# A change to a kernel

A Trainium2 kernel in Tile. Each change is traced through the code before it is run; then its result is given, and at the end why.

## The inputs

From the reference program:

~~~python
D_MODEL = 1024
BATCH = 1
SEQ = 1024
DEPTH = 1
MIX_WIDTH = D_MODEL
HEAD_DIM = 64
N_HEADS = (MIX_WIDTH // 2) // HEAD_DIM
N_KV_HEADS = 2
ATTN_WIDTH = N_HEADS * HEAD_DIM
KV_WIDTH = N_KV_HEADS * HEAD_DIM
CONV_CH = MIX_WIDTH - ATTN_WIDTH
CONV_GROUPS = CONV_CH // HEAD_DIM
CONV_W = 31
IN_WIDTH = ATTN_WIDTH + 2 * KV_WIDTH + 2 * CONV_CH
Q_BLOCK = 128
GRID_W = 64
ROPE_THETA = 10000.0
ROPE_AXIS_DIM = HEAD_DIM // 2
N_KEYS = 128
N_EXPERTS = N_KEYS * N_KEYS
PEER_HEADS = 8
PEER_DQ = 256
PEER_TOPK = 16
TOKEN_CHUNK = 128
EPS = 1e-6
kernel_name = "hybrid_conv_gqa_peer_encoder"
_drawn_inputs = setup_inputs
def setup_inputs(seed: int = 0) -> dict:
    key = jax.random.key(seed)
    ks = jax.random.split(key, 16)
    f32 = jnp.float32
    nrm = lambda k, shp, sc: jax.random.normal(k, shp, f32) * sc
    return {
        "x": nrm(ks[0], (BATCH, SEQ, D_MODEL), 1.0),
        "norm1_g": 1.0 + nrm(ks[1], (D_MODEL,), 0.02),
        "w_in": nrm(ks[2], (D_MODEL, IN_WIDTH), D_MODEL ** -0.5),
        "q_norm_g": 1.0 + nrm(ks[3], (HEAD_DIM,), 0.02),
        "k_norm_g": 1.0 + nrm(ks[4], (HEAD_DIM,), 0.02),
        "conv_dw": nrm(ks[5], (CONV_W, 1, CONV_CH), CONV_W ** -0.5),
        "conv_b": nrm(ks[6], (CONV_CH,), 0.01),
        "conv_ln_g": 1.0 + nrm(ks[7], (CONV_CH,), 0.02),
        "conv_ln_b": nrm(ks[8], (CONV_CH,), 0.01),
        "w_out": nrm(ks[9], (MIX_WIDTH, D_MODEL), MIX_WIDTH ** -0.5),
        "norm2_g": 1.0 + nrm(ks[10], (D_MODEL,), 0.02),
        "peer_wq": nrm(ks[11], (D_MODEL, PEER_HEADS * PEER_DQ), D_MODEL ** -0.5),
        "peer_keys": nrm(ks[12], (2, N_KEYS, PEER_DQ // 2), (PEER_DQ // 2) ** -0.5),
        "peer_u": nrm(ks[13], (N_EXPERTS, D_MODEL), D_MODEL ** -0.5),
        "peer_v": nrm(ks[14], (N_EXPERTS, D_MODEL), 0.3),
        "final_g": 1.0 + nrm(ks[15], (D_MODEL,), 0.02),
    }
def setup_inputs(seed=0):
    import zlib
    import numpy as np
    out = dict(_drawn_inputs(seed))
    spreads = {}
    factors = {'norm1_g': 3.265,
     'q_norm_g': 8.0,
     'k_norm_g': 8.0,
     'conv_b': 14.269,
     'conv_ln_g': 11.79,
     'conv_ln_b': 23.676,
     'norm2_g': 9.994,
     'final_g': 8.215}
    for name, (base, spread) in spreads.items():
        noise = np.random.default_rng([zlib.crc32(name.encode()), seed]).standard_normal(out[name].shape)
        drawn = base * np.exp(spread * noise) if base else spread * noise
        out[name] = __import__('jax').numpy.asarray(drawn.astype(out[name].dtype))
    for name, factor in factors.items():
        out[name] = (out[name] * factor).astype(out[name].dtype)
    return out
~~~

## The kernel

This version passes the check below. Parts that the changes do not touch are left out, as marked.

~~~python
from contextlib import ExitStack
import ml_dtypes
import numpy as np
import concourse.bass as bass
import concourse.tile as tile
from concourse import mybir
F32 = mybir.dt.float32
F32R = mybir.dt.float32r
BF = mybir.dt.bfloat16
I32 = mybir.dt.int32
U32 = mybir.dt.uint32
AF = mybir.ActivationFunctionType
ALU = mybir.AluOpType
AX = mybir.AxisListType
PSUM = bass.MemoryType.PSUM
RIGHT = "right"
DRAM = bass.MemoryType.DRAM
P = 128
D = 1024
T = 1024
NT = T // P
DC = D // P
NH = 8
HD = 64
CW = 31
PAD = (CW - 1) // 2
NCT = 4
# ... lines 28 to 39 left out
WIN = 2
NVI = 3
NO2 = 2
GPE = 1.4
GCOST = 3.0
KT = 2
GLAST = 1
# ... lines 47 to 54 stand in the diff
KB = 2.6
# ... lines 56 to 68 stand in the diff
    V, A, G, PE, SY = nc.vector, nc.scalar, nc.gpsimd, nc.tensor, nc.sync
    def f(ap):
        return ap.bitcast(F32)
    def bc(ap, n, axis):
        s = list(ap.shape)
        return ap.unsqueeze(axis).to_broadcast(s[:axis] + [n] + s[axis:])
    def row(name):
# ... lines 76 to 80 left out
    const = ctx.enter_context(tc.tile_pool(name="const", bufs=1))
    small = ctx.enter_context(tc.tile_pool(name="small", bufs=4))
    dram = ctx.enter_context(tc.tile_pool(name="dram", bufs=1, space=DRAM))
# ... lines 84 to 89 left out
    def rpow(dst, src, n, scale):
        m = small.tile([P, 16], F32, name="rp")
        G.tensor_scalar(m[:, :n], src, scale, EPS, op0=ALU.mult, op1=ALU.add)
        G.tensor_tensor(dst, m[:, :n], mhalf[:, :n], op=ALU.pow)
    def rms_scale(src, junk):
        ss = small.tile([P, 1], F32, name="ss")
        A.activation(junk, src, AF.Square, accum_out=ss[:])
# ... lines 97 to 99 left out
    def split(hi, lo, src, hi_eng=A, lo_eng=V):
        if hi_eng is A:
            A.copy(hi, src)
        else:
            hi_eng.tensor_copy(hi, src)
        lo_eng.tensor_tensor(lo, src, f(hi), op=ALU.subtract)
    def mm3(ps, ah, al, bh, bl, start, stop):
        PE.matmul(ps, ah, bh, start=start, stop=False)
        PE.matmul(ps, ah, bl, start=False, stop=False)
        PE.matmul(ps, al, bh, start=False, stop=stop)
    with ExitStack() as fr:
        qk = fr.enter_context(tc.tile_pool(name="qk", bufs=1))
        Q = qk.tile([P, NT, NH * HD], F32, name="Q")
        KP = qk.tile([P, 2, T], F32R, name="KP")
        VV = qk.tile([P, NT, 2, 2, HD], F32R, name="VV")
        fold = qk.tile([P, HD], F32, name="fold")
        SY.dma_start(fold[:], I["fold"])
        cw = qk.tile([P, NCT, CW], F32, name="cw")
        cvec = qk.tile([P, 3, NCT], F32, name="cvec")
# ... lines 119 to 146 stand in the diff
            def add(self, gen, key, front=False):
                it = (gen, key)
                self.q.insert(0, it) if front else self.q.append(it)
            def adv(self, n):
                while n > 0 and self.q:
                    if next(self.q[0][0], "end") == "end":
                        left.discard(self.q.pop(0)[1])
# ... lines 154 to 160 stand in the diff
            st.enter_context(tc.manual_schedule())
            g1 = a_.tile([P, D], F32, name="g1", tag="w", bufs=12)
            gq = a_.tile([P, 4, HD], F32, name="gq")
            HT = [[a_.tile([P, 4, 512], F32R, name=f"HT{p}_{i}") for i in range(4)] for p in range(2)]
            raws = {}
            def hT(p, dc, t0, n):
                th, o = divmod(t0, 512)
                return HT[p][th * 2 + dc // 4][:, dc % 4, o:o + n]
# ... lines 169 to 180 left out
            order += [("ag", b) for c in (0, 1) for b in (NCT + c, c)]
            order += [("kv", j) for j in range(2)] + [("q", j) for j in range(4)]
            order += [("ag", b) for b in (NCT + 2, 2)]
            ol = dict(i=0)
            def more(n=1):
                for _ in range(n):
# ... lines 187 to 189 left out
            def prep_a(t):
                h = raws[("x", t)]
                rs = rms_scale(h[:], y[1][:])
                V.scalar_tensor_tensor(h[:], h[:], rs[:], g1[:], op0=ALU.mult, op1=ALU.mult)
            def prep_b(t):
                h = raws.pop(("x", t))
                th, o = divmod(t * P, 512)
                for q4 in range(2):
                    pt = ps.tile([P, 4, P], F32, name="ptA", tag="t", bufs=4)
                    for j in range(4):
                        dc = q4 * 4 + j
                        PE.transpose(pt[:, j, :], h[:, dc * P:(dc + 1) * P], ident[:])
                    split(HT[0][th * 2 + q4][:, :, o:o + P], HT[1][th * 2 + q4][:, :, o:o + P], pt[:])
                more()
            WAG, WQ, PA = {}, {}, {}
            def wsplit_ag(b, lo_eng=V):
                raw = raws.pop(("ag", b))
                hl = [a_.tile([P, DC, P], F32R, name="wag", tag="w", bufs=12) for _ in range(2)]
                split(hl[0][:], hl[1][:], raw[:].rearrange("p (c n) -> p c n", c=DC), lo_eng=lo_eng)
                WAG[b] = hl
                more()
            def wsplit_q(kind, j, lo_eng):
                raw = raws.pop((kind, j))
                hl = [a_.tile([P, D], F32R, name=f"w{kind}{p}{j}", tag="w", bufs=12) for p in range(2)]
                split(hl[0][:], hl[1][:], raw[:], lo_eng=lo_eng)
# ... lines 215 to 237 stand in the diff
                per = D // n
                for dc in range(DC):
                    for s3 in range(3):
                        w = WQ[kind, dc // per][(0, 1, 0)[s3]]
                        PE.matmul(p[:, :n], hT((0, 0, 1)[s3], dc, t * P, P), w[:, dc % per * n:(dc % per + 1) * n],
                                  start=dc == 0 and s3 == 0, stop=dc == DC - 1 and s3 == 2)
# ... lines 244 to 249 left out
            def rope_ld(t):
                r = a_.tile([P, 4, HD], F32, name="rope", tag="rope", bufs=3)
                SY.dma_start(r[:, 0:2, :], I["rope"][t])
                RP[t] = r
            def rope_w(t, g0):
                r = RP[t]
                for cs in range(2):
                    V.tensor_tensor(r[:, 2 + cs, :], r[:, cs, :], gq[:, g0 + cs, :], op=ALU.mult)
            def norm1(t, src, nh, tag):
                sq = a_.tile([P, nh * HD], F32, name="sq", tag=tag, bufs=RH if tag == "h" else 3)
                A.activation(sq[:], src, AF.Square)
                ss = small.tile([P, 10], F32, name="ss10")
                V.tensor_reduce(ss[:, :nh], sq[:].rearrange("p (h d) -> p h d", d=HD), axis=AX.X, op=ALU.add)
                rs10 = small.tile([P, 10], F32, name="rs10")
                rpow(rs10[:, :nh], ss[:, :nh], nh, 1.0 / HD)
                NQ[t, nh] = rs10
            def norm2(t, src, nh, tag, dst):
                rs10 = NQ.pop((t, nh))
                rope = RP[t]
                n = a_.tile([P, nh, HD], F32, name="h", tag=tag, bufs=RH if tag == "h" else 3)
                V.tensor_tensor(n[:], src.rearrange("p (h d) -> p h d", d=HD), bc(rs10[:, :nh], HD, 2), op=ALU.mult)
                t2 = a_.tile([P, nh, HD], F32, name="t2", tag=tag, bufs=RH if tag == "h" else 3)
                for half in range(2):
# ... lines 273 to 275 left out
                    V.tensor_tensor(o, i0, bc(i1, nh, 1), op=ALU.mult)
                G.tensor_tensor(n[:], n[:], bc(rope[:, 2, :], nh, 1), op=ALU.mult)
                G.tensor_tensor(dst, n[:], t2[:], op=ALU.add)
            def k1(t):
                norm1(t, PK[t][:, 0:128], 2, "nk")
                v = PK[t][:, 128:256].rearrange("p (k d) -> p k d", k=2)
                split(VV[:, t, :, 0, :], VV[:, t, :, 1, :], v)
            def k2(t):
                kr = a_.tile([P, 2, HD], F32, name="kr", tag="kr", bufs=2)
                norm2(t, PK.pop(t)[:, 0:128], 2, "nk", kr[:])
                KR[t] = kr
            def k3(t):
                kr = KR.pop(t)
                kd = a_.tile([P, 2, 2, HD], F32, name="kd", tag="kd", bufs=1)
                V.tensor_copy(kd[:], bc(kr[:], 2, 2))
                pk = ps.tile([P, 4, P], F32, name="pk", tag="t", bufs=4)
# ... lines 292 to 294 left out
                A.copy(dst, pk[:, 0:2, :])
                V.tensor_tensor(dst[HD:], pk[HD:, 0:2, :], f(dst[HD:]), op=ALU.subtract)
            def q1(t):
                norm1(t, PQ[t][:], 8, "h")
            def q2(t):
                norm2(t, PQ.pop(t)[:], 8, "h", Q[:, t, :].rearrange("p (h d) -> p h d", d=HD))
# ... lines 301 to 309 left out
            wsplit_ag(7, G)
            prep_a(3)
            prep_b(2)
            wsplit_ag(3, G)
            prep_b(3)
            prep_a(4)
            SY.dma_start(cw[:], I["conv_w"])
            SY.dma_start(cvec[:], I["conv_vec"])
            for j, nm in enumerate(["q_norm_g", "k_norm_g"]):
                a = I[nm]
                SY.dma_start(gq[:, 2 * j, :], row(nm))
                for b4 in range(4):
# ... lines 322 to 347 stand in the diff
                        ag_mm(c, th, k)
                        if c == 0 and th == 1:
                            wsplit_ag(1 + 4 * k)
                        if c == 1 and th == 0:
# ... lines 352 to 370 stand in the diff
            def kb(t):
                k2(t)
                RP.pop(t)
            def qa(t):
                rope_w(t, 0)
                q1(t)
# ... lines 377 to 390 left out
            for t in range(NT):
                q_mm(t)
                if t == 0:
                    ka(NT - 1)
                    kb(NT - 2)
                    k3(NT - 3)
                    kb(NT - 1)
# ... lines 398 to 403 stand in the diff
                if t > 1:
                    q2(t - 2)
                if t + 1 < NT:
                    rope_ld(t + 1)
                if t == 2:
                    wsplit_ag(6, V)
                if t == 4:
                    wsplit_ag(2, V)
            for th in range(2):
                for k in (1, 0):
                    ag_mm(2, th, k)
                    if th == 0 and k == 1:
                        qa(NT - 1)
                        q2(NT - 2)
# ... lines 418 to 431 stand in the diff
        g2p = ExitStack()
        g2 = g2p.enter_context(tc.tile_pool(name="g2p", bufs=1, side=RIGHT)).tile([P, D], F32, name="g2")
        with ExitStack() as st:
# ... lines 435 to 442 stand in the diff
            V.tensor_scalar(chalf[:], cvec[:, 1:3, :], 0.5, None, op0=ALU.mult)
            def layernorm_steps(th):
                vv = small.tile([P, 4], F32, name="vv")
                rv = small.tile([P, 4], F32, name="rv")
                s_ = slice(th * 512, th * 512 + 512)
                yield "p"
                pm = side_bank("pm")
                for c in range(NCT):
                    PE.matmul(pm[:], avg[:], y[c][:, s_], start=c == 0, stop=c == NCT - 1)
                for c in range(NCT):
# ... lines 453 to 456 left out
                for t2 in (0, 2):
                    yield "q"
                    qs = {}
                    for t4 in (t2, t2 + 1):
                        qs[t4] = b_.tile([P, 4, P], F32, name="csq", tag="csq", bufs=2)
                        for c in range(NCT):
                            A.activation(qs[t4][:, c, :], y[c][:, th * 512 + t4 * P:th * 512 + t4 * P + P], AF.Square)
                    yield "p"
                    if t2 == 0:
                        pv = side_bank("pv")
                    for t4 in (t2, t2 + 1):
                        for c in range(NCT):
                            PE.matmul(pv[:, 2 * t4:2 * t4 + 2], qs[t4][:, c, :], ones[:, 0:2], start=c == 0, stop=c == NCT - 1)
# ... lines 470 to 473 left out
                dg = b_.tile([P, 4, P], F32, name="dg", tag="csq", bufs=2)
                for t4 in range(4):
                    V.tensor_scalar(dg[:, t4, :], ident[:], rv[:, t4:t4 + 1], None, op0=ALU.mult)
                yield "p"
                pr = side_bank("pr")
                for t4 in range(4):
                    PE.matmul(pr[:, t4 * P:(t4 + 1) * P], ones[:], dg[:, t4, :], start=True, stop=True)
                for c in range(NCT):
                    if c % 2 == 0:
                        yield "q"
                    V.tensor_tensor(y[c][:, s_], y[c][:, s_], pr[:], op=ALU.mult)
                    G.tensor_scalar(y[c][:, s_], y[c][:, s_], chalf[:, 0, c:c + 1], chalf[:, 1, c:c + 1], op0=ALU.mult, op1=ALU.add)
                aux.append(silu_steps(th))
                if th:
                    aux.append(wo_raws())
            def silu_steps(th):
                s_ = slice(th * 512, th * 512 + 512)
                for c in range(NCT + 1):
                    if c < NCT:
                        m = cm_.tile([P, 512], F32, name="th", tag="cm", bufs=2)
                        A.activation(m[:], y[c][:, s_], AF.Tanh)
                    if c > 0:
                        V.scalar_tensor_tensor(y[c - 1][:, s_], mp[:], 1.0, y[c - 1][:, s_], op0=ALU.add, op1=ALU.mult)
                    mp = m
                    yield
            aux = []
            def aux_adv():
                while aux:
                    if next(aux[0], "end") != "end":
                        return
                    aux.pop(0)
            WO = {}
            def wo_split(c):
                WO[c] = [b_.tile([P, D], F32R, name=f"wo{c}{p}", tag="wo", bufs=8)[:] for p in range(2)]
                split(*WO[c], X[:, 4 + c, :], lo_eng=G)
                x_load(4 + c)
            def x_load(t):
                SY.dma_start(X[:, t, :], I["x"][t * P:(t + 1) * P, :])
            def mms(po, mT, c0, n0, cs):
                for c in cs:
                    mm3(po, mT[0][:, c, :], mT[1][:, c, :], WO[c0 + c][0][:, n0:n0 + 512], WO[c0 + c][1][:, n0:n0 + 512],
                        c == 0, c == 3)
            def mixed():
# ... lines 517 to 531 stand in the diff
                    yield "c"
                    V.tensor_tensor(X[:, t, n0:n0 + 512], X[:, t, n0:n0 + 512], po[:], op=ALU.add)
            def outproj_conv():
                mts, pos = {}, {}
                def mk(t):
                    mts[t] = mixed()
                    for c in range(NCT):
                        split(mts[t][0][:, c, :], mts[t][1][:, c, :], y[c][:, t * P:(t + 1) * P])
                def xadd(t):
                    V.tensor_tensor(X[:, t, :], X[:, t, :], pos.pop(t)[:], op=ALU.add)
                seq = [*range(NG, NT), *range(NG)]
                mk(seq[0])
                for j, t in enumerate(seq):
                    if j + 1 < NT:
                        mk(seq[j + 1])
                    pos[t] = ps.tile([P, D], F32, name="pwo", tag="S", bufs=2)
# ... lines 548 to 550 left out
                    if j:
                        xadd(seq[j - 1])
                        if j < 3:
                            junk = b_.tile([P, T], F32, name="Pm", tag="Pm", bufs=2)
                            RS2[seq[j - 1]] = rms_scale(X[:, seq[j - 1], :], junk[:])
                xadd(seq[-1])
            def wo_raws():
                for c in range(4, 8):
                    yield
                    r = cv.tile([P, D], F32, name="wor", tag="hp", bufs=4)
                    SY.dma_start(r[:], I["w_out"][c])
                    WO[c] = r
            def wo_conv():
                for c in range(4, 8):
                    hl = [PT[p][:, c - 4].rearrange("p a b -> p (a b)") for p in range(2)]
                    split(hl[0], hl[1], WO[c][:], lo_eng=V if c % 2 else G)
                    WO[c] = hl
            units = [(t, h) for t in range(NT) for h in range(NH)]
            NU = len(units)
            QD, qT, Pm_, mo_, sums_, S_ = {}, {}, {}, {}, {}, {}
            pend = []
            convq = []
            side = dict(it=None, ln=0)
# ... lines 574 to 580 stand in the diff
                hit = it[1] == s
                if hit:
                    it[1] = next(it[0], None)
                side["it"] = it if it[1] is not None else None
                return hit
            def qd_copy(g):
                t, h = units[4 * g]
                qd = b_.tile([P, 4, 2, HD], F32, name="qd", tag="qd", bufs=1)
                A.copy(qd[:], bc(Q[:, t, h * HD:(h + 4) * HD].rearrange("p (h d) -> p h d", d=HD), 2, 2))
                QD[g] = qd
            def qt_make(g):
                qd = QD.pop(g)
                pt = ps.tile([P, 4, P], F32, name="ptq", tag="pt", bufs=2)
                for j in range(4):
                    PE.transpose(pt[:, j, :], qd[:, j].rearrange("p a b -> p (a b)"), ident[:])
                qh = b_.tile([P, 4, P], F32R, name="qh", tag="qh", bufs=2)
                ql = b_.tile([P, 4, P], F32R, name="ql", tag="ql", bufs=2)
                split(qh[:], ql[:], pt[:])
                qT[g] = (qh, ql)
            def s_mm(u):
                t, h = units[u]
                kv = h // (NH // 2)
                qh, ql = qT[u // 4]
                S = ps.tile([P, T], F32, name="S", tag="S", bufs=2)
# ... lines 605 to 613 left out
            def s_exp(u):
                t, h = units[u]
                S = S_.pop(u)
                if h == 0:
                    sums_[t] = small.tile([P, NH], F32, name="sums")
                mx = MX.pop(u)
                Pm = b_.tile([P, T], F32, name="Pm", tag="Pm", bufs=2)
                A.activation(Pm[:], S[:], AF.Exp, bias=mx[:], accum_out=sums_[t][:, h:h + 1])
                Pm_[u] = Pm
            PT = [b_.tile([P, 4, NT, P], F32R, name=f"PT{p}") for p in range(2)]
            def p_tr(u, q4):
                Pm = Pm_[u] if q4 == 0 else Pm_.pop(u)
                pt = ps.tile([P, 4, P], F32, name="ptP", tag="pt", bufs=2)
                for j in range(4):
                    PE.transpose(pt[:, j, :], Pm[:, (q4 * 4 + j) * P:(q4 * 4 + j + 1) * P], ident[:])
                split(PT[0][:, u % 4, q4 * 4:q4 * 4 + 4, :], PT[1][:, u % 4, q4 * 4:q4 * 4 + 4, :], pt[:])
            OT = {}
            def pv(u):
                t, h = units[u]
                kv = h // (NH // 2)
                op = ps.tile([P, 2 * P + P], F32, name="ot", tag="op", bufs=1)
                ot = op[:, :2 * P].rearrange("p (a q) -> p a q", a=2)
                for kt in range(NT):
                    for p in range(2):
                        PE.matmul(ot, VV[:, kt, kv].rearrange("p a d -> p (a d)"), PT[p][:, u % 4:u % 4 + 2, kt, :],
                                  start=kt == 0 and p == 0, stop=kt == NT - 1 and p == 1)
                os_ = b_.tile([P, 2, P], F32, name="os", tag="os", bufs=1)
                A.copy(os_[:], ot)
                OT[u] = (op, os_)
            def pfold(u):
# ... lines 644 to 650 stand in the diff
                rz = small.tile([P, 2], F32, name="rz")
                V.reciprocal(rz[:], sums_[t][:, h:h + 2])
# ... lines 653 to 659 stand in the diff
            for t in range(4):
                x_load(t)
            qd_copy(0)
            qt_make(0)
            s_mm(0)
            s_mm(1)
# ... lines 666 to 668 left out
            for u in range(NU + 4):
                g = (u + 4) // 4
                def parts(ch):
                    if ch == "0" and u < NU:
                        p_tr(u, 0)
                    elif ch == "1" and u < NU:
                        p_tr(u, 1)
                    elif ch == "e" and u + 1 < NU:
                        s_exp(u + 1)
                    elif ch == "d" and u % 4 == 0 and 4 * g < NU:
                        qd_copy(g)
                    elif ch == "s" and u + 2 < NU:
                        s_mm(u + 2)
                    elif ch == "m" and u + 2 < NU:
                        s_max(u + 2)
                    elif ch == "q" and u % 4 == 1 and 4 * g < NU and (u + 3) // 4 == g:
                        qt_make(g)
                    elif ch == "v" and u % 2 == 0 and 0 < u <= NU:
                        pv(u - 2)
                    elif ch == "f" and u % 2 == 1 and 1 < u <= NU + 1:
                        pfold(u - 3)
                    elif ch == "p":
# ... lines 691 to 710 stand in the diff
            ct_v.adv(1000)
            ct_p.adv(1000)
            while side["ln"] < 2:
                convq.append(layernorm_steps(side["ln"]))
                side["ln"] += 1
            while convq or aux or 7 not in WO:
# ... lines 717 to 720 left out
            while side["it"] is not None or pend:
# ... lines 722 to 732 left out
    gp = ctx.enter_context(tc.tile_pool(name="gp", bufs=1))
    h_ = ExitStack()
    hp_ = h_.enter_context(tc.tile_pool(name="hnp", bufs=1))
    HN = [hp_.tile([P, DC, TD], F32R, name=f"HN{p}") for p in range(2)]
    rp = h_.enter_context(tc.tile_pool(name="rp", bufs=1))
    QB = rp.tile([P, 3, 512], F32, name="QB")
    uu = h_.enter_context(tc.tile_pool(name="uu", bufs=1))
    ph_ = ExitStack()
    psh = ph_.enter_context(tc.tile_pool(name="psH", bufs=1, space=PSUM))
    u_ = ExitStack()
    tk = u_.enter_context(tc.tile_pool(name="tk", bufs=1))
    up = u_.enter_context(tc.tile_pool(name="up", bufs=1))
    psu = u_.enter_context(tc.tile_pool(name="psU", bufs=1, space=PSUM))
    u_.enter_context(tc.manual_schedule())
# ... lines 747 to 755 left out
    def hnorm_a(t, wp, g2):
        h = wp.tile([P, D], F32, name="hn", tag="hn", bufs=2)
        rs = RS2.pop(t) if t in RS2 else rms_scale(X[:, t, :], h[:])
        V.scalar_tensor_tensor(h[:], X[:, t, :], rs[:], g2[:], op0=ALU.mult, op1=ALU.mult)
        if t < NG:
            A.dma_start(HND[t], h[:])
        return h
    def hnorm_b(t, h):
        dst, o = (HG, t * P) if t < NG else (HN, (t - NG) * P)
        for q4 in range(2):
            pt = psu.tile([P, 4, P], F32, name="ptH", tag="g", bufs=2)
            for j in range(4):
                PE.transpose(pt[:, j, :], h[:, (q4 * 4 + j) * P:(q4 * 4 + j + 1) * P], ident[:])
            split(dst[0][:, q4 * 4:q4 * 4 + 4, o:o + P], dst[1][:, q4 * 4:q4 * 4 + 4, o:o + P], pt[:])
# ... lines 770 to 777 left out
    hb = dict(n=0)
# ... lines 779 to 781 left out
    def wsplit(b):
        if b < len(blocks):
            hi = uu.tile([P, DC, P], F32R, name="wqh", tag="uh", bufs=2)
            lo = uu.tile([P, DC, P], F32R, name="wql", tag="ul", bufs=2)
            split(hi[:], lo[:], wst.pop(("raw", b))[:], lo_eng=V if b < 2 * PH else G)
            wst["w", b] = (hi, lo)
    def wmat(b, s):
        p, blk = blocks[b]
        (src, o, t0, n) = passes[p][s]
# ... lines 791 to 793 left out
        for dc in range(DC):
            mm3(pq[:, :N], hi[:, dc, :], lo[:, dc, :], src[0][:, dc, o * P:o * P + N],
                src[1][:, dc, o * P:o * P + N], dc == 0, dc == DC - 1)
        if s == len(passes[p]) - 1:
            wst.pop(("w", b))
    def wevac(b, s):
# ... lines 800 to 802 left out
        A.copy(qt[:, :N], wst.pop(("pq", b, s))[:, :N])
# ... lines 804 to 812 left out
    def wstore(b, s):
        p, blk = blocks[b]
        (src, o, t0, n) = passes[p][s]
        so = QB[:, 2, :].rearrange("p (t n) -> p t n", n=NK)[:, :n, :]
        A.copy(so, wst.pop(("sp", b, s))[:, :n, :])
        A.dma_start(SD[t0:t0 + n, :, blk, :].rearrange("t p n -> p t n"), so)
        stored[p, s, blk] = clk["t"]
    stored = {}
    clk = dict(t=0.0)
# ... lines 822 to 840 left out
    def top16(items, n):
        rs = []
        for src, vals, idx in items:
            V.max(vals[:, 0:8], src)
        for src, vals, idx in items:
            V.max_index(idx[:, 0:8], vals[:, 0:8], src)
        for src, vals, idx in items:
            r = tk.tile([P, NK], F32, name="mr", tag="mr", bufs=2)
            V.match_replace(r[:, :n], vals[:, 0:8], src, NEG)
            rs.append(r)
        for (src, vals, idx), r in zip(items, rs):
            V.max(vals[:, 8:16], r[:, :n])
        for (src, vals, idx), r in zip(items, rs):
# ... lines 854 to 866 left out
    def topk2(t):
# ... lines 868 to 870 left out
        V.tensor_scalar(xf[:, 0], xf[:, 0], float(NK), None, op0=ALU.mult)
        cs = tk.tile([P, PH, NCAND], F32, name="cs", tag="cs", bufs=1)
        ci = tk.tile([P, PH, NCAND], F32, name="ci", tag="ci", bufs=1)
        for (dst, src) in ((cs, v), (ci, xf)):
            o = 0
            a = 0
            while a < KK:
# ... lines 878 to 881 left out
                G.tensor_tensor(dst[:, :, o:o + na * nb].rearrange("p h (a b) -> p h a b", a=na),
                                bc(src[:, 0, :, a:b], nb, 3), bc(src[:, 1, :, 0:nb], na, 2), op=ALU.add)
# ... lines 884 to 895 left out
        A.activation(d[:], d[:], AF.Exp)
        e = tk.tile([P, PH, KK], F32, name="e", tag="e", bufs=1)
        eqs = {}
        def diff(hd):
            if hd < PH:
                eqs[hd] = tk.tile([P, KK, NCAND], F32, name="eq", tag="eq", bufs=2)
                io = iota[:, :NCAND].unsqueeze(1).to_broadcast([P, KK, NCAND])
                G.tensor_tensor(eqs[hd][:], bc(pf[:, hd, :], NCAND, 2), io, op=ALU.subtract)
# ... lines 904 to 906 left out
        for hd in range(PH):
            eq = eqs.pop(hd)
            V.scalar_tensor_tensor(eq[:], eq[:], 0.0, bc(ci[:, hd, :], KK, 1), op0=ALU.is_equal, op1=ALU.mult)
            V.tensor_reduce(e[:, hd, :], eq[:], axis=AX.X, op=ALU.add)
# ... lines 911 to 913 left out
        V.tensor_reduce(z[:], d[:], axis=AX.X, op=ALU.add)
# ... lines 915 to 917 left out
        g = pool.tile([P, PH * KK], F32, name=f"g{t}" if t < NG else "g", **({} if t < NG else dict(tag="g", bufs=1)))
        V.tensor_tensor(g[:].rearrange("p (h k) -> p h k", h=PH), d[:], bc(rz[:], KK, 2), op=ALU.mult)
        ei = pool.tile([P, PH * KK], I32, name=f"ei{t}" if t < NG else "ei", **({} if t < NG else dict(tag="ei", bufs=1)))
# ... lines 921 to 924 left out
        else:
# ... lines 926 to 931 left out
            V.tensor_tensor(ii, fi[:], fi[:], op=ALU.mult)
# ... lines 933 to 941 left out
            for b in range(4):
                r = slice(b * 32, b * 32 + 32)
                for y, a in enumerate((fi, qi, ii)):
                    A.copy(L[y * 32:y * 32 + 32, b, 0:2, :], a[r, :, :])
                yield HOLD
                for y in range(3):
                    A.copy(L[y * 32:y * 32 + 32, b, 2, :], gs[r, y, :])
# ... lines 949 to 952 left out
    gs_ = dict(g=0, prep=0, ev=0, diff=0)
# ... lines 954 to 964 left out
    def gprep(g):
        d1, d2 = dsq.pop(g)
        o2 = gb.tile([P, 4, NK], F32, name="o2", tag="o2", bufs=NO2)
        A.activation(o2[:], d2[:], AF.Relu, bias=1.0)
        o1 = gb.tile([P, 4, NK], F32, name="o1", tag="o1", bufs=2)
        A.activation(o1[:], d1[:], AF.Relu)
# ... lines 971 to 977 left out
    def gevac(g):
        pg = gps.pop(g)
        b, q = divmod(g, TB // 4)
        if q == 0:
            gblk[b] = [gb.tile([P, NK // GQ, TB], F32, name="gblk", tag="gblk", bufs=NGB) for _ in range(GQ)]
        w = NK // GQ
        for k in range(GQ):
            A.copy(gblk[b][k][:, :, q * 4:q * 4 + 4].rearrange("p i t -> p t i"), pg[:, :, k * w:k * w + w])
        if q == TB // 4 - 1:
            for k in range(GQ):
                A.dma_start(GD[b, :, k * w:k * w + w, :], gblk[b][k][:])
            gblk.pop(b)
    class Gather:
        def __init__(self):
# ... lines 992 to 997 left out
            self.ps = None
# ... lines 999 to 1010 left out
        def to_psum(self, ps):
            self.ps = ps
            if self.nc < self.limit:
                ph, t, k = self.seq[self.nc]
                if k:
                    A.copy(ps, X[:, t, :] if ph else self.h(t))
        def issue(self):
            ph, t, k = self.seq[self.ni]
            if self.slots is None:
                rows = [rp.tile([P, NG, D], F32, name="rows", tag="HG", bufs=2) for _ in range(2)]
                self.slots = [r[:, j, :] for r in rows for j in range(NG)]
            r = self.slots.pop(0)
            G.indirect_dma_start(out=r, out_offset=None, in_=I["peer_v" if ph else "peer_u"],
# ... lines 1024 to 1033 left out
        def adv(self, n=1):
            for _ in range(n):
                if not self.ready():
                    return
                self.fill()
                ph, t, k = self.seq[self.nc]
                r = self.rows.pop(self.nc)
                self.nc += 1
                ps = self.ps
                if ph == 0:
                    h = self.h(t) if ps is None else ps
                    if k == 0:
                        self.hh[t] = gp.tile([P, P], F32, name=f"hh{t}")
                        if ps is not None:
                            self.stage(t)
                            A.copy(ps, self.staged[t])
                            self.slots.append(self.staged.pop(t))
                    jk = QB[:, 2, :].bitcast(BF)
                    V.scalar_tensor_tensor(jk, r, 1.0, h, op0=ALU.mult, op1=ALU.mult,
                                           accum_out=self.hh[t][:, k:k + 1])
                else:
                    if k == 0:
                        aa = gp.tile([P, P], F32, name=f"aa{t}")
                        A.activation(aa[:], self.hh[t][:], AF.Gelu_apprx_tanh)
                        V.tensor_tensor(aa[:], aa[:], gg[t][:], op=ALU.mult)
                        self.aa[t] = aa
                    xt = X[:, t, :]
                    if k == 0 and ps is not None:
                        A.copy(ps, xt)
                    to = xt if ps is None else ps
                    V.scalar_tensor_tensor(to, r, self.aa[t][:, k:k + 1], to, op0=ALU.mult, op1=ALU.add)
                    if k == P - 1 and ps is not None:
                        A.copy(xt, ps)
                self.slots.append(r)
                if ph and k == P - 4 and t + 1 < NG and ps is not None:
                    self.stage(t + 1)
# ... lines 1070 to 1082 left out
    def HE(i):
        return G if i in UI and UI[i] <= KM else A
    def usplit(i):
# ... lines 1086 to 1088 left out
        split(uh[:], ul[:], raw[:], hi_eng=HE(i), lo_eng=V if i in UI and UI[i] > KM else G)
        UW[i] = (uh, ul)
    def useg(i, hps, d0, d1):
        uh, ul = UW[i]
        for dc in range(d0, d1):
            for st3 in range(3):
                for j, (a, b) in enumerate(segs):
                    PE.matmul(hps[:, j, :b - a], (uh, uh, ul)[st3][:, dc, :], HN[(0, 1, 0)[st3]][:, dc, a:b],
                              start=dc == 0 and st3 == 0, stop=dc == DC - 1 and st3 == 2)
        if d1 == DC:
            UW.pop(i)
    def gelu_(hps, pool, bufs):
        ho = pool.tile([P, TD], F32, name="ho", tag="ho", bufs=bufs)
        A.activation(ho[:].rearrange("p (a b) -> p a b", a=len(segs)), hps[:, :len(segs), :SW], AF.Gelu_apprx_tanh)
        return ho
    korder = [3, 4, 5, 0, 6, 7, 1, 2]
    ks = dict(n1=0, n2=0, gen=None, ld=0, credit=0.0, last="")
# ... lines 1106 to 1136 left out
    def k_gat():
        if not ks.get("gat") or not gat.ready():
            return None
        gat.adv(1)
        return GCOST
    def kstep():
# ... lines 1143 to 1145 left out
        for nm, fn in order:
            c = fn()
# ... lines 1148 to 1188 left out
    ust = dict(i=0, seg=0, hps=None, prev=None)
    def ustep():
# ... lines 1191 to 1197 left out
        sg = ust["seg"]
        if sg == 0:
            ust["hps"] = hbank([P, 2, 512], "hps")
        useg(US[i], ust["hps"], 2 * sg, 2 * sg + 2)
        if sg == 1 and ust["prev"] is not None:
            ho = gelu_(ust["prev"], up, 1)
            SY.dma_start(HDm[i - 1], ho[:])
        if sg == 1 and i < KM:
# ... lines 1206 to 1214 left out
    with tc.tile_pool(name="wp", bufs=1) as wp:
# ... lines 1216 to 1224 left out
        for j, t in enumerate(order):
# ... lines 1226 to 1230 left out
            if j >= NA - 1:
                for _ in range(2):
# ... lines 1233 to 1235 left out
    gb = u_.enter_context(tc.tile_pool(name="gb", bufs=1))
# ... lines 1237 to 1260 left out
    with ExitStack() as vs:
        vp = vs.enter_context(tc.tile_pool(name="vp", bufs=1))
        gat.slots += [vp.tile([P, D], F32, name="rx", tag="rx", bufs=NROW)[:] for _ in range(NROW)]
        psv = vs.enter_context(tc.tile_pool(name="psV", bufs=1, space=PSUM))
        gf = None
        fq = []
        def final(t):
            o = gat.slots.pop(0)
            fq.append((t, o, rms_scale(X[:, t, :], o)))
            if len(fq) > FD:
                final2()
        def final2():
            t, o, rs = fq.pop(0)
            V.scalar_tensor_tensor(o, X[:, t, :], rs[:], gf, op0=ALU.mult, op1=ALU.mult)
            SY.dma_start(out[t * P:(t + 1) * P, :], o)
            gat.slots.append(o)
# ... lines 1277 to 1294 left out
        def vsplit(i):
# ... lines 1296 to 1298 left out
            split(vh[:], vl[:], raw[:], lo_eng=G)
            CH[i] = (vh, vl)
        hfree = [vp.tile([P, TD], F32, name=f"ho{j}")[:] for j in range(2)]
        hfree.append(QB[:, 0:2, :].rearrange("p a b -> p (a b)")[:, :TD])
# ... lines 1303 to 1306 left out
        def amake1(i):
            ho = HO[i]
            for hf in range(2):
                o = ho[:, hf * HT_:(hf + 1) * HT_].rearrange("p (b t) -> p b t", t=TB)
                V.tensor_tensor(o, o, gl[i - i % GCH, hf][:, :, i % GCH, :], op=ALU.mult)
            ah = vp.tile([P, TD], F32R, name="ah", tag="ah", bufs=WIN + 1)
            A.copy(ah[:], ho)
            AL[i] = ah
        def amake2(i):
# ... lines 1316 to 1319 left out
            hfree.append(ho)
        def uhalf(i, hf, ps, d0=0, d1=DC):
            a, b = segs[hf]
            uh, ul = UW[i]
            for dc in range(d0, d1):
                for st3 in range(3):
                    PE.matmul(ps[:, :b - a], (uh, uh, ul)[st3][:, dc, :], HN[(0, 1, 0)[st3]][:, dc, a:b],
                              start=dc == 0 and st3 == 0, stop=dc == DC - 1 and st3 == 2)
# ... lines 1328 to 1331 left out
        def ugelu(ho, hf, ps):
            a, b = segs[hf]
            A.activation(ho[:, a:b], ps[:, :b - a], AF.Gelu_apprx_tanh)
# ... lines 1335 to 1340 left out
        ug = dict(g=0, split=0, load=0, ps=None)
        def uahead():
            m = ug["g"] // 4
            if ug["split"] < min(m + 2, len(ulist)):
                usplit(ulist[ug["split"]])
                ug["split"] += 1
# ... lines 1347 to 1349 left out
        def ugroup():
# ... lines 1351 to 1354 left out
            if ug["split"] <= m:
                uahead()
            if d == 0:
                ug["ps"] = ubank()
            uhalf(i, hf, ug["ps"], d * DC // 2, (d + 1) * DC // 2)
            if d == 1:
                if hf == 0:
                    HO[i] = hfree.pop(0)
                ugelu(HO[i], hf, ug["ps"])
# ... lines 1364 to 1369 left out
        def rotate(w, i, wide):
# ... lines 1371 to 1376 left out
            for c in todo:
                ah, al, vh, vl = *AL[c], *CH[c]
                mm3(pr, ah[:, t * P:(t + 1) * P], al[:, t * P:(t + 1) * P], vh[:, n:n + 512],
                    vl[:, n:n + 512], c == todo[0], c == i)
            V.tensor_tensor(X[:, NG + t, n:n + 512], X[:, NG + t, n:n + 512], pr, op=ALU.add)
        ga = psv.tile([P, D], F32, name="ga")
        vs.enter_context(tc.manual_schedule())
# ... lines 1384 to 1406 left out
        def accum(i, js):
            ah, al, vh, vl = *AL[i], *CH[i]
            for j in js:
                t, n = pers[j]
                mm3(acc[j][:], ah[:, t * P:(t + 1) * P], al[:, t * P:(t + 1) * P], vh[:, n:n + 512],
# ... lines 1412 to 1511 left out
~~~

## The check

Each version is built for the chip and then run in the instruction-level simulator with its race detector on. The run must end, and the outputs must be finite and agree with the reference within bounds. A version can fail by a data race, a semaphore race, a deadlock, NaN or inf, wrong values, a read of memory that it has not written, or a refusal by the build. The simulator fills memory that was never written with NaN and refuses most reads of bytes that still belong to an earlier tile. Tile gives a tile its slot at its first write; tiles of one tag take their slots in the order in which the code first writes them, while other ready work may be reordered; a deadlock over slots is found when the kernel is built.

## Change 1, to the kernel above

~~~diff
--- before.py
+++ after.py
@@ -47,8 +47,8 @@
 FD = 2
 HOLD = -1.0
 ORD = "c01esmdqvpf"
-AV1 = 2
-AV0 = 1
+ORD2 = "c01pesmdcqvpf"
+AV0 = 2
 GQ = 4
 NGB = 5
 NS = 2
@@ -56,13 +56,13 @@
 NROW = 1
 RB = 2
 RH = 4
-CP1 = 3
-CP3 = 2
-AP1 = 1
+CP1 = 2
+CP2 = 1
+CP3 = 1
 AP0 = 2
-CV1 = 6
-CV2 = 3
-CV3 = 6
+CV1 = 7
+CV2 = 4
+CV3 = 5
 def peer_block(tc, I, out):
     nc = tc.nc
     ctx = ExitStack()
@@ -119,28 +119,28 @@
         y = [qk.tile([P, T], F32, name=f"y{c}") for c in range(NCT)]
         cv = fr.enter_context(tc.tile_pool(name="cv", bufs=4))
         cm_ = fr.enter_context(tc.tile_pool(name="cm", bufs=1))
+        psT = fr.enter_context(tc.tile_pool(name="psT", bufs=1, space=PSUM))
         hp = [None] * NCT
-        def taps_v(c, o):
-            yo = y[c][:, o:o + 512]
-            V.tensor_scalar(yo, hp[c][:, o:o + 512], cw[:, c, 0:1], cvec[:, 0, c:c + 1], op0=ALU.mult, op1=ALU.add)
+        def side_bank(name):
+            return psT.tile([P, 512], F32, name=name, tag="x", bufs=1)
+        def taps_v(c, o, n=512):
+            yo = y[c][:, o:o + n]
+            ac = side_bank("ac")[:, :n]
+            V.tensor_scalar(ac, hp[c][:, o:o + n], cw[:, c, 0:1], cvec[:, 0, c:c + 1], op0=ALU.mult, op1=ALU.add)
             yield
             for w in range(1, CW):
-                V.scalar_tensor_tensor(yo, hp[c][:, w + o:w + o + 512], cw[:, c, w:w + 1], yo, op0=ALU.mult, op1=ALU.add)
+                V.scalar_tensor_tensor(ac if w < CW - 1 else yo, hp[c][:, w + o:w + o + n], cw[:, c, w:w + 1], ac,
+                                       op0=ALU.mult, op1=ALU.add)
                 yield
-        def taps_p(c, o):
-            yo = y[c][:, o:o + 512]
-            G.tensor_scalar(yo, hp[c][:, o:o + 512], cw[:, c, 0:1], cvec[:, 0, c:c + 1], op0=ALU.mult, op1=ALU.add)
+        def taps_p(c, o, n=512):
+            yo = y[c][:, o:o + n]
+            G.tensor_scalar(yo, hp[c][:, o:o + n], cw[:, c, 0:1], cvec[:, 0, c:c + 1], op0=ALU.mult, op1=ALU.add)
             yield
             for w in range(1, CW):
                 m = cm_.tile([P, 512], F32, name="cm", tag="cm", bufs=2)
-                src = hp[c][:, w + o:w + o + 512]
-                if alone["on"]:
-                    G.tensor_scalar(m[:], src, cw[:, c, w:w + 1], 0.0, op0=ALU.mult, op1=ALU.add)
-                else:
-                    A.activation(m[:], src, AF.Copy, scale=cw[:, c, w:w + 1])
-                G.tensor_tensor(yo, yo, m[:], op=ALU.add)
+                G.tensor_scalar(m[:, :n], hp[c][:, w + o:w + o + n], cw[:, c, w:w + 1], 0.0, op0=ALU.mult, op1=ALU.add)
+                G.tensor_tensor(yo, yo, m[:, :n], op=ALU.add)
                 yield
-        alone = dict(on=False)
         class Steps:
             def __init__(self):
                 self.q = []
@@ -154,7 +154,10 @@
                     else:
                         n -= 1
         ct_v, ct_p = Steps(), Steps()
-        left = {(c, o) for c in range(NCT) for o in (0, 512)}
+        left = set()
+        def taps(q, fn, c, o, n=512, front=False):
+            left.add((c, o))
+            q.add(fn(c, o, n), (c, o), front)
         with ExitStack() as st:
             a_ = st.enter_context(tc.tile_pool(name="A", bufs=1))
             ps = st.enter_context(tc.tile_pool(name="psA", bufs=2, space=PSUM))
@@ -215,23 +218,22 @@
                 WQ[kind, j] = hl
                 more()
             def ag_mm(c, th, k):
-                if k == 1:
-                    PA[c, th] = ps.tile([P, 2, 512], F32, name="pa", tag="big", bufs=2)
+                PA[c, th, k] = ps.tile([P, 512], F32, name="pa", tag="big", bufs=3)
                 w = WAG[k * NCT + c]
                 for dc in range(DC):
-                    mm3(PA[c, th][:, k, :], w[0][:, dc, :], w[1][:, dc, :],
+                    mm3(PA[c, th, k][:], w[0][:, dc, :], w[1][:, dc, :],
                         hT(0, dc, th * 512, 512), hT(1, dc, th * 512, 512), dc == 0, dc == DC - 1)
             def ag_sg(c, th):
                 sg = y[2][:, th * 512:(th + 1) * 512]
-                A.activation(sg, PA[c, th][:, 1, :], AF.Sigmoid)
-                PA[c, th] = (PA[c, th], sg)
+                A.activation(sg, PA.pop((c, th, 1))[:], AF.Sigmoid)
+                PA[c, th] = sg
             def ag_mul(c, th):
-                pa, sg = PA.pop((c, th))
+                pa, sg = PA.pop((c, th, 0)), PA.pop((c, th))
                 if th == 0:
                     hp[c] = cv.tile([P, T + 2 * PAD], F32, name=f"hp{c}", tag="hp")
                     V.memset(hp[c][:, :PAD], 0.0)
                     V.memset(hp[c][:, PAD + T:], 0.0)
-                V.tensor_tensor(hp[c][:, PAD + th * 512:PAD + (th + 1) * 512], pa[:, 0, :], sg, op=ALU.mult)
+                V.tensor_tensor(hp[c][:, PAD + th * 512:PAD + (th + 1) * 512], pa[:], sg, op=ALU.mult)
             PK, PQ, NQ, KR = {}, {}, {}, {}
             def proj(kind, t, n):
                 p = ps.tile([P, 512], F32, name=f"p{kind}", tag="t", bufs=4)
@@ -322,26 +324,26 @@
                     SY.dma_start(gq[:, 2 * j + 1, b4 * 16:b4 * 16 + 16],
                                  bass.AP(tensor=a.tensor, offset=a.offset + (b4 ^ 1) * 16, ap=[[0, P], [1, 16]]))
             ag_mm(3, 0, 1)
+            ag_sg(3, 0)
             prep_b(4)
             prep_a(5)
             prep_a(6)
             ag_mm(3, 0, 0)
             prep_b(5)
             prep_a(7)
-            ag_sg(3, 0)
             prep_b(6)
             prep_b(7)
             ag_mul(3, 0)
             V.tensor_scalar(gq[:, 0:2, :], gq[:, 0:2, :], HD ** -0.5, None, op0=ALU.mult)
             ag_mm(3, 1, 1)
+            ag_sg(3, 1)
             wsplit_ag(4, G)
             ag_mm(3, 1, 0)
-            ag_sg(3, 1)
             wsplit_ag(0, G)
             ag_mul(3, 1)
             WAG.pop(3), WAG.pop(7)
             for o in (0, 512):
-                ct_v.add(taps_v(3, o), (3, o))
+                taps(ct_v, taps_v, 3, o)
             for c in (0, 1):
                 for th in range(2):
                     for k in (1, 0):
@@ -352,19 +354,20 @@
                             wsplit_q("kv", 1 - k, (V, G)[k])
                         if c == 1 and th == 1:
                             wsplit_q("q", 1 - k, (V, G)[k])
-                        ct_v.adv(1)
                         if k == 0:
+                            ag_mul(c, th)
+                        else:
                             ag_sg(c, th)
-                            ag_mul(c, th)
-                        ct_v.adv(CV1 - 1)
-                        ct_p.adv(CP1 - th)
+                        ct_v.adv(CV1)
+                        ct_p.adv(CP1)
                 WAG.pop(c), WAG.pop(c + 4)
                 if c == 0:
-                    for o in (0, 512):
-                        ct_p.add(taps_p(0, o), (0, o))
+                    taps(ct_p, taps_p, 0, 0)
+                    taps(ct_p, taps_p, 0, 512, 256)
                 else:
-                    ct_v.add(taps_v(1, 0), (1, 0), True)
-                    ct_v.add(taps_v(1, 512), (1, 512))
+                    taps(ct_v, taps_v, 1, 0)
+                    taps(ct_v, taps_v, 1, 512)
+                    taps(ct_v, taps_v, 0, 768, 256)
             def ka(t):
                 rope_w(t, 2)
                 k1(t)
@@ -398,6 +401,7 @@
                 else:
                     qa(t - 1)
                     ct_v.adv(CV2)
+                    ct_p.adv(CP2)
                 if t == 1:
                     k3(NT - 2)
                     k3(NT - 1)
@@ -418,14 +422,14 @@
                         ct_v.adv(1)
                         q2(NT - 1)
                     if k == 0:
+                        ag_mul(2, th)
+                    else:
                         ag_sg(2, th)
-                        ag_mul(2, th)
                     if th == 0 or k == 1:
                         ct_v.adv(CV3)
-                    if th == 0:
                         ct_p.adv(CP3)
-            ct_p.add(taps_p(2, 0), (2, 0), True)
-            ct_v.add(taps_v(2, 512), (2, 512))
+            taps(ct_p, taps_p, 2, 0)
+            taps(ct_v, taps_v, 2, 512)
         xp = ctx.enter_context(tc.tile_pool(name="xp", bufs=1, side=RIGHT))
         X = xp.tile([P, NT, D], F32, name="X")
         RS2 = {}
@@ -435,8 +439,6 @@
             b_ = st.enter_context(tc.tile_pool(name="B", bufs=1))
             ps = st.enter_context(tc.tile_pool(name="psB", bufs=1, space=PSUM))
             st.enter_context(tc.manual_schedule())
-            def side_bank(name):
-                return ps.tile([P, 512], F32, name=name, tag="x", bufs=1)
             avg = b_.tile([P, P], F32, name="avg")
             V.memset(avg[:], 1.0 / 512)
             chalf = b_.tile([P, 2, NCT], F32, name="chalf")
@@ -517,15 +519,15 @@
                 return [b_.tile([P, 4, P], F32R, name=f"mT{p}", tag=f"mT{p}", bufs=2) for p in range(2)]
             def outproj(t, src):
                 yield "p"
-                pt = ps.tile([P, 4, P], F32, name="pmT", tag="x", bufs=1)
+                pt = side_bank("pmT")[:].rearrange("p (a b) -> p a b", a=4)
                 for j in range(4):
                     PE.transpose(pt[:, j, :], src[:, j * P:(j + 1) * P], ident[:])
                 yield "c"
                 mT = mixed()
-                split(mT[0][:], mT[1][:], pt[:])
+                split(mT[0][:], mT[1][:], pt)
                 for n0 in (0, 512):
                     yield "p"
-                    po = ps.tile([P, 512], F32, name="pwo", tag="x", bufs=1)
+                    po = side_bank("pwo")
                     mms(po[:], mT, 0, n0, (0, 1))
                     yield "p"
                     mms(po[:], mT, 0, n0, (2, 3))
@@ -574,7 +576,7 @@
             def slot(s):
                 it = side["it"]
                 if it is None:
-                    if not pend and not convq:
+                    if ct_v.q or not pend and not convq:
                         return
                     it = (convq or pend).pop(0)
                     it = [it, next(it)]
@@ -644,7 +646,7 @@
                 t, h = units[u]
                 op, os_ = OT.pop(u)
                 if h == 0:
-                    mo_[t] = b_.tile([P, NH, HD], F32, name="mo", tag="mo", bufs=2)
+                    mo_[t] = Q[:, t, :].rearrange("p (h d) -> p h d", d=HD)
                 fo = op[:, 2 * P:].rearrange("p (h d) -> p h d", d=HD)
                 for j in range(2):
                     PE.matmul(fo[:, j, :], os_[:, j, :], fold[:], start=True, stop=True)
@@ -653,7 +655,7 @@
                 V.tensor_tensor(mo_[t][:, h:h + 2, :], fo, bc(rz[:], HD, 2), op=ALU.mult)
                 if h == NH - 2:
                     mo = mo_.pop(t)
-                    pend.append(outproj(t, mo[:].rearrange("p a b -> p (a b)")))
+                    pend.append(outproj(t, mo.rearrange("p a b -> p (a b)")))
             for c in range(4):
                 SY.dma_start(X[:, 4 + c, :], I["w_out"][c])
             SY.dma_start(g2[:], row("norm2_g"))
@@ -691,20 +693,15 @@
                         return slot("p")
                     elif ch == "c":
                         slot("c")
-                for ch in ORD:
-                    r = parts(ch)
-                    if ch == "p":
-                        busy = r
-                alone["on"] = True
-                ct_p.adv(AP1 if busy else AP0)
-                alone["on"] = False
+                for ch in (ORD2 if len(pend) + len(convq) > 1 and not ct_v.q else ORD):
+                    parts(ch)
+                ct_p.adv(AP0)
                 if u in (1, 3, 5, 7):
                     wo_split(u // 2)
-                if not convq and not aux:
-                    ct_v.adv(AV1 if busy else AV0)
+                ct_v.adv(AV0)
                 aux_adv()
                 for th in range(2):
-                    if side["ln"] == th and not any(o == th * 512 for _, o in left):
+                    if side["ln"] == th and not any(o // 512 == th for _, o in left):
                         convq.append(layernorm_steps(th))
                         side["ln"] += 1
                 slot("q")
~~~

### Trace

1. Hunks in order.
- Constants: `AV1`, `AP1` go; `ORD2` arrives; `AV0`=2, `CP1`=2, `CP2`=1, `CP3`=1, `CV1..3`=7,4,5.
- Taps: new PSUM pool `psT`, tag "x", bufs=1. `taps_v` accumulates in `ac` and writes `y` on the last tap. `taps_p` uses only G. Both take a width `n`.
- `left` starts empty and is filled by `taps`.
- `ag_mm`/`ag_sg`/`ag_mul`: one-bank tiles, tag "big", bufs=3, key `(c, th, k)`.
- Preamble: `ag_sg(3, *)` moves earlier.
- c loop: sigmoid after k=1, product after k=0; channel 0 is split 512+256 on `ct_p` and 256 on `ct_v`.
- q loop and c=2 loop: new advances; `front` is dropped.
- Phase B: `side_bank` comes from `psT`; `outproj` uses it; `slot` is gated on `ct_v.q`; `mo_[t]` becomes a view of `Q`; the unit loop picks `ORD2` or `ORD`.

2. PSUM space. Phase A: `psT` 1 bank, "big" 3×1, "t" 4×1, which is 8. The old form was 2×2+4 = 8, so no other tag in `psA` held a bank. Phase B: "S" 2×2, "pt" 2, "op" 384 fp32 = 1 bank, "x" 1, again 8. It fits exactly.

3. Are the operands of `taps_v` legal? `V.scalar_tensor_tensor(ac ..., hp[c][...], cw[...], ac, ...)` has one tensor input from SBUF and one from PSUM. The Trainium skill (PSUM) allows VectorE one PSUM tensor input and requires 4-byte writes; both hold. Tap 0 writes `ac[:, :n]` before tap 1 reads it. At w=30 the output is `yo` and the input is the sum through w=29, so all 31 taps count. GpSimd in `taps_p` touches only `hp`, `cm`, `y`, `cw` and `cvec`, all in SBUF.

4. Coverage of `y`. Channel 3: v 0, 512. Channel 0: p 0–511, p 512–767, v 768–1023. Channel 1: v 0, 512. Channel 2: p 0, v 512. Nothing is missing. The furthest read is 30+768+256 = 1054 = T+2·PAD, in bounds. Each channel's taps are added after both `ag_mul` calls for it, so the column at PAD+512 is written before (c,0) reads it.

5. Sigmoid scratch. `ag_sg` writes `y[2]` half th, and `ag_mul(c, th)` reads it before the next c writes that half. `ag_sg(3, 1)` uses the other half from (3,0). Channel 2 taps are added after `ag_mul(2, 1)`. Keys: `PA.pop((c, th, 1))`, then `PA[c, th] = sg`, then pops of `(c, th, 0)` and `(c, th)`; all exist. The junk use of `y[1]` in `prep_a(7)` precedes any channel 1 taps.

6. "big" slots: (3,0,1) s0, (3,0,0) s1, (3,1,1) s2, (3,1,0) s0. The last needs `ag_sg(3, 0)`, already emitted. From there every tile's reader comes right after its matmuls, so a fourth tile always finds its predecessor's reader earlier in the code. The last, (2,1,0), is the same.

7. Can tag "x" with one slot deadlock? `ac` is live over 31 steps. Within `ct_v` the generators must not interleave. `self.q.insert(0, it)` would interleave them, but every `taps(ct_v, ...)` leaves `front=False`. The queue is (3,0),(3,512),(1,0),(1,512),(0,768),(2,512), strictly first to last. The next `side_bank` call runs only after the previous generator ended.

8. Other "x" users are `layernorm_steps` and `outproj`, both driven by `slot`. A new item starts only past `if ct_v.q or not pend and not convq: return`. Nothing is added to `ct_v` in phase B, so once empty it stays empty. Roughly 186 steps in all, about 100 done in phase A, leaving about 86; at two per unit it empties near u=43. `adv` pops the ended generator before the queue reads as empty, so no later tap can follow a matmul into the bank. `outproj` items run one at a time: `pmT`, then `pwo` twice, each read before the next one's first write. `pm`, `pv`, `pr` follow each other in the same way. Should taps remain, `ct_v.adv(1000)` precedes the drains.

9. Bank contents. After V has written `ac`, the first matmul in a group has start=True (`c == 0`), which by the Trainium skill's PSUM page clears the bits and overwrites. The stale partial sum cannot leak in. The engine hand-over from V to PE goes through the one tag slot, whose release Tile orders.

10. Tag "cm", bufs=2: `silu_steps` holds `mp` over a yield while `taps_p` could take two tiles per unit. Does that meet? Silu 0 follows layernorm 0, which needs no key with `o // 512 == 0`. The key (2,0) is now last in `ct_p`, behind (0,0) and (0,512). So `ct_p` is empty before layernorm 0 is queued. About 18 of 93 steps happen in phase A, the rest by about u=38. The two do not meet.

11. Tag "hp": `wo_raws` reuses four slots. It is added after layernorm 1, which comes after layernorm 0, so both halves' keys have left. All reads of `hp` are emitted earlier.

12. `mo_[t] = Q[:, t, :]...`: does `pfold` overwrite queries still wanted? Unit 8t is folded at u=8t+3. `qd_copy(2t)` runs at u=8t−4 (t=0 before the loop), and `qd_copy(2t+1)` at u=8t. For t=0: reads before the loop and at u=0, first write at u=3. For t=3: reads at 20 and 24, write at 27. For t=7: reads at 52 and 56, write at 59. A's read and V's write of `Q` are a tracked dependency. The long wait of `outproj` until about u=43 would have exhausted two "mo" buffers; with a separate row of `Q` per t nothing is recycled. `mo.rearrange` acts on an access pattern and gives [P,512].

13. `ORD2` contains 0,1,e,s,m,d,q,v,f in the same relative order as `ORD`, so the Pm, S, qT and PT rotations keep their order. The extra "c" and "p" only step the single generator further, and each step emits producers before consumers. `busy` has no printed reader left. mT and csq have one generator at a time.

14. The first layernorm may be queued near u=38 while (2,512) still runs; it waits at the gate of step 8. Layernorm 1 follows near u=43. Leftover `pend` items go to the drain loops; their bodies are left out, but their conditions cover `convq`, `aux`, `WO` and `pend`. Unseen lines naming `alone`, `AV1` or `AP1` cannot be judged.

15. Weighing: no fault found. The riskiest new access is the long-lived `ac` in a one-slot bank shared with PE work, closed by `if ct_v.q or not pend and not convq`. Next is writing `mo` over `Q`, closed by the `qd_copy` timing. The forecast is a pass, with some doubt left for the omitted lines.

Verdict before the run: it passes the check (chance of passing: 88 in 100).

### Result

The version passed the check. It also gave the right result on a Trainium2 chip.

## Why change 1 passed

A near version deadlocked:

~~~text
DeadlockException: Deadlock detected!
Tile wor_4856 (needed by I-4857, InstDMACopy from kernel.py::563) is waiting for a slot of tag 'hp' of pool 'cv' (bufs=4); all of that tag's slots are held by hp0_506, hp2_1687, wor_4818, wor_4837.
Tile mo_2723 (needed by I-2728, InstTensorTensor from kernel.py::655) is waiting for a slot of tag 'mo' (without tag= or offset=, a tile's tag is its name) of pool 'B' (bufs=2); all of that tag's slots are held by mo_1973, mo_2354.
Tile ot_2762 (needed by I-2763, InstMatmult from kernel.py::640) is waiting for a slot of tag 'op' of pool 'psB' (bufs=1); all of that tag's slots are held by ot_2673.
[cut]
~~~

From that version to this one:

~~~diff
--- before.py
+++ after.py
@@ -647,5 +647,5 @@
                 op, os_ = OT.pop(u)
                 if h == 0:
-                    mo_[t] = b_.tile([P, NH, HD], F32, name="mo", tag="mo", bufs=2)
+                    mo_[t] = Q[:, t, :].rearrange("p (h d) -> p h d", d=HD)
                 fo = op[:, 2 * P:].rearrange("p (h d) -> p h d", d=HD)
                 for j in range(2):
@@ -656,5 +656,5 @@
                 if h == NH - 2:
                     mo = mo_.pop(t)
-                    pend.append(outproj(t, mo[:].rearrange("p a b -> p (a b)")))
+                    pend.append(outproj(t, mo.rearrange("p a b -> p (a b)")))
             for c in range(4):
                 SY.dma_start(X[:, 4 + c, :], I["w_out"][c])
~~~

The most fragile place is the wait that the gate `if ct_v.q or not pend and not convq:` puts on `outproj`. `ct_v` has 6 × 31 = 186 tap steps. The printed advances of phase A do 56 + 28 + 15 + 1 = 100 of them, and two per unit clear the other 86 near u=43. Until then nothing reads a finished attention row.

A two-slot `mo` tag cannot bridge that. Rows 0 and 1 hold both slots, and row 2 is first written at u=19. The near version's message shows this: `mo_2723`, needed by the InstTensorTensor that writes `mo_[t]`, waits on `mo_1973` and `mo_2354`. That stuck instruction also reads `fo`, so `ot_2673` likely stays held for the same reason and blocks `ot_2762`. The `hp` line is likely downstream too, since `wo_raws` comes last.

`mo_[t] = Q[:, t, :].rearrange(...)` takes no slot and gives each t its own row. It is safe because row t's last `qd_copy` is at u=8t and the first write at u=8t+3. The deciding rule, from the message, is that a new tile needs a slot whose earlier tile has been released.

The trace in hindsight. The forecast was right, for the right cause. Step 12 decided it: it tested the `Q` overwrite at t=0, 3 and 7, and said the wait "would have exhausted two "mo" buffers", which the near version's run shows. Its units (20, 24, 27 and 52, 56, 59) recount correctly, as do the 186, 100 and 86 of step 8 and the 18 of 93 in step 10. Part of step 8 (the reads of `pm` and `pv`) rests on left-out lines. The pass settles that for the checker, along with step 14's doubt about `alone`, `AV1` and `AP1`; the chip run gave the right result.

To carry over. When a change postpones the consumer of a rotating tile, count how many tiles of that tag are first written before the consumer is emitted and compare with `bufs`. If the tile becomes a view of an older buffer, check that buffer's last read against the first new write.
